# A change to a kernel

A Trainium2 kernel in raw Bass. Each change is traced through the code before it is run; then its result is given, and at the end why.

## The inputs

From the reference program:

~~~python
D_MODEL = 1024
BATCH = 1
SEQ = 256
DEPTH = 1
GRID_W = 64
CTX_LEN = 256
ATT_HEADS = 16
ATT_KV_HEADS = 4
ATT_HEAD_DIM = 64
ATT_GROUP = ATT_HEADS // ATT_KV_HEADS
WINDOW = 128
ATT_BLOCK = 128
ROPE_BASE = 10000.0
ATT_SCALE = ATT_HEAD_DIM ** -0.5
ML_HEADS = 4
ML_QK_DIM = 128
ML_V_DIM = 256
ML_CHUNK = 128
D_FF = 2816
CONV_W = 3
EPS = 1e-6
NEG_INF = -1e30
ATT_Q_W = ATT_HEADS * ATT_HEAD_DIM
ATT_KV_W = ATT_KV_HEADS * ATT_HEAD_DIM
ML_QK_W = ML_HEADS * ML_QK_DIM
ML_V_W = ML_HEADS * ML_V_DIM
ML_GATE_W = 2 * 2 * ML_HEADS
IN_SPLITS = (ATT_Q_W, ATT_KV_W, ATT_KV_W, ML_QK_W, ML_QK_W, ML_V_W, ML_V_W, ML_GATE_W, D_MODEL, D_MODEL)
IN_W = ATT_Q_W + 2 * ATT_KV_W + 2 * ML_QK_W + 2 * ML_V_W + ML_GATE_W + 2 * D_MODEL
DEPTH_2 = 2
HEAD_DIM = 64
H_FOX = 8
H_SB = 8
N_HEADS = H_FOX + H_SB
MIX_WIDTH = N_HEADS * HEAD_DIM
ATTN_IN = 3 * MIX_WIDTH + H_FOX
CONV_WIDTH = D_MODEL
CONV_K = 3
FFN_CONV_K = 3
Q_BLOCK = 128
N_ATTN = (DEPTH_2 + 1) // 2
def setup_inputs(seed=0):
    out = dict(first_inputs(seed))
    for name, value in second_inputs(seed + 1).items():
        if name != "x":
            out[name + "_2"] = value
    return out
def setup_inputs(seed=0):
    import zlib
    import numpy as np
    out = dict(_drawn_inputs(seed))
    spreads = {}
    factors = {'norm1_w': 8.0,
     'q_norm_w': 8.0,
     'k_norm_w': 8.0,
     'attn_sink': 8.0,
     'ml_norm_w': 25.28,
     'norm2_w': 7.335,
     'conv_b': 7.72,
     'attn_norm_2': 2.929,
     'fox_q_gain_2': 23.746,
     'fox_k_gain_2': 8.0,
     'sb_q_gain_2': 39.201,
     'sb_k_gain_2': 35.077,
     'conv_norm_2': 8.0,
     'ffn_norm_2': 8.0}
    for name, (base, spread) in spreads.items():
        noise = np.random.default_rng([zlib.crc32(name.encode()), seed]).standard_normal(out[name].shape)
        drawn = base * np.exp(spread * noise) if base else spread * noise
        out[name] = jnp.asarray(drawn.astype(out[name].dtype))
    for name, factor in factors.items():
        out[name] = (out[name] * factor).astype(out[name].dtype)
    return out
~~~

## The kernel

This version passes the check below. Parts that the changes do not touch are left out, as marked.

~~~python
import concourse.bass as bass
from concourse import mybir
from contextlib import ExitStack
import numpy as np
P = 128
D = 1024
KC = D // P
T = 256
HD = 64
FF = 2816
NF = FF // P
RING = 6
# ... lines 13 to 75 left out
C_KEEP = 514
C1_MASKB, C1_MF, C1_MB, C1_COS, C1_SIN, C1_ROT = 0, 0, 128, 384, 640, 896
C1_N = 1024
# ... lines 79 to 91 left out
A_KT, A_QT, A_V, A_AK, A_AV, A_AQ, A_MO, A_WORK = 0, 2048, 3072, 7184, 8208, 9232, 11280, 13328
# ... lines 93 to 96 left out
def build(nc, xc_d, ccol_d, params_d, const_d, const1_d, const2_d, wgate_d, wf_d, stream_d, out_d):
# ... lines 98 to 100 left out
    with ctx:
        def sb(name, shape, dt=f32):
            return ctx.enter_context(nc.sbuf_tensor(name, shape, dt))
        def sem(name):
            return ctx.enter_context(nc.semaphore(name))
        raw = sb("raw", [P, RING, 1024])
        whi = sb("whi", [P, RING, 1024], f32r)
        wlo = sb("wlo", [P, RING, 1024], f32r)
        X = sb("X", [P, KC, 2 * T])
        H = sb("H", [P, 4 * KC * T], f32r)
        Hh, Hl = (H[:, 2 * KC * T * i:2 * KC * T * (i + 1)].rearrange("p (k n) -> p k n", k=KC) for i in range(2))
# ... lines 112 to 114 left out
        dh = sb("dh", [P, 2, T], f32r)
        dl = sb("dl", [P, 2, T], f32r)
        AR = sb("arena", [P, A_END])
        K0 = sb("k0", [P, C_KEEP])
        KX = sb("kx", [P, C1_N])
        PR = sb("params", [P, N_PARAMS])
        MOD = sb("mod", [P, KC, 2, 2])
        MODB = sb("modb", [P, 4 * KC])
        SC = sb("sc", [P, 2 * KC])
# ... lines 124 to 130 stand in the diff
        maskA = K0[:, C_MASKA:C_MASKA + P]
        def pr(name, a=0, b=None, rows=slice(None)):
            lo, hi = PC[name]
            return PR[rows, lo + a:(hi if b is None else lo + b)]
        def ar(at, n, rows=slice(None)):
            return AR[rows, at:at + n]
        kT = ar(A_KT, 2048).rearrange("p (h t) -> p h t", h=4)
        qT = ar(A_QT, 1024).rearrange("p (h t) -> p h t", h=4)
# ... lines 139 to 146 left out
        identm, maskm = dh[:, 0, 0:P], [dh[:, 0, P:2 * P], dh[:, 1, 0:P]]
# ... lines 148 to 160 left out
        uT = sb("uT", [P, 4, 36])
        emT = sb("emT", [P, 2, 36])
        mden = SM[:, 192:196]
        rows_read = SM[:, 340:341]
# ... lines 165 to 173 left out
        selv = K0[:, C_SELV:C_SELV + 2]
# ... lines 175 to 177 left out
        c_across = ar(A_MO + 4 * T, D)
        ROWJ = sb("junk", [P, T], mybir.dt.bfloat16)
# ... lines 180 to 195 left out
        def wait_rest(eng, s):
            eng.wait_ge(rest_done[BY_VECTOR[s]], REST_COUNT[s])
        S = {n: sem(n) for n in (
            "silu_c", "half_out", "bias1", "shift_hi", "vh_done", "vl_done", "rc_ps", "c_clear", "blank", "wg_clear", "wg_put", "sq_ready", "sq_sum", "y0_done", "hh_done", "wg_hi", "evac_a", "gate_act", "em_done", "qk_sq",
            "row_act", "ctx_exp", "lat_exp", "ml_sq", "ml_act", "att_exp", "sink_act", "recip_out", "sig_done", "t_hi",
            "down_hi", "centre", "silu_done", "f_act", "sb_l", "sb_w", "fox_exp", "t2_hi", "cu_c", "mix_t",
            "x_ready", "half_sum", "x_unit", "x_unit_pool", "b_scale", "newton", "h32_done", "hl_done", "small", "mod_ready", "evac_v", "gate_add",
            "rows_ready", "em_arg", "ut_ready", "rq_done", "arg_done", "pmul_done", "comb_done",
# ... lines 204 to 210 stand in the diff
        block = ctx.enter_context(nc.Block())
        LOOPS = {f: FFN_LOOPS for f in FFN_STARTS}
        @block.sync
        def _(sp):
            def load(r, m=None):
                if r >= RING:
                    kind, n = STREAM[r - RING]
                    if kind == "mod" and n < MOD_FIRST:
# ... lines 219 to 231 left out
            while r < len(STREAM):
# ... lines 233 to 238 left out
                else:
                    load(r)
                    if r == RAW_OF_MOD[MOD_FIRST - 1]:
                        sp.dma_start(K0[:, C_MASKA:C_KEEP], const_d[:, C_MASKA:C_KEEP]).then_inc(s_k0b, 16)
                        sp.dma_start(PR[:, P_EARLY:N_PARAMS], params_d[:, P_EARLY:N_PARAMS]).then_inc(s_par2, 16)
                    if r == RAW_OF_W[N_MK + 2]:
                        sp.dma_start(KX[:, :], const1_d).then_inc(s_kx, 16)
# ... lines 246 to 252 left out
        def _(pool):
            pool.memset(NG[:, :, :], 0.0).then_inc(S["blank"], 1)
            pool.memset(c_cols, 0.0).then_inc(S["c_clear"], 1)
            pool.dma_start(K0[:, 0:C_MASKA], const_d[:, 0:C_MASKA]).then_inc(s_k0, 16)
# ... lines 257 to 259 left out
            def rest(s, m=None):
                pool.wait_ge(hi_done, s + 1 if m is None else s + 1 + RING * m)
                slot, rslot = s % RING, RAW_OF_W[s] % RING
                pool.tensor_tensor(wlo[:, slot, :], raw[:, rslot, :], whi[:, slot, :].bitcast(f32),
                                   ALU.subtract).then_inc(rest_done[0], 1)
            pool.wait_ge(S["wg_hi"], 1)
            pool.tensor_tensor(wgl[:, :, :].rearrange("p k n -> p (k n)"), wg_raw,
                               wgh[:, :, :].rearrange("p k n -> p (k n)").bitcast(f32), ALU.subtract)\
# ... lines 268 to 282 left out
            while s < S_END:
# ... lines 284 to 290 left out
                else:
                    if s == S_ATT2:
                        pool.wait_ge(S["att_out"], 8)
                        pool.wait_ge(S["x_ready"], 8)
                        pool.dma_start(KX[:, 0:C2_N], const2_d).then_inc(s_kx2, 16)
# ... lines 296 to 300 left out
                    if s == MV_ONES_AT:
                        pool.wait_ge(S["hl_done"], 16)
                        pool.memset(mV[:, :, :, T:V_COLS], 1.0).then_inc(S["v_ones"], 1)
# ... lines 304 to 345 left out
        def held_pair(first, n, i):
            if first == S_BRANCH and i == n - 1:
                return Hl[:, 2, T:2 * T], Hl[:, 3, T:2 * T]
            if first == S_BRANCH or i < n - 2:
                return dh[:, i % 2, :], dl[:, i % 2, :]
# ... lines 351 to 360 left out
        LAT = [(0, 0, 0, 256, KX[:, C1_MF:C1_MF + 256]), (0, 1, 128, 128, KX[:, C1_MF:C1_MF + 128]),
               (1, 0, 0, 128, KX[:, C1_MB + 128:C1_MB + 256]), (1, 1, 0, 256, KX[:, C1_MB:C1_MB + 256])]
        LAT_AT = [0, 256, 384, 512]
        def p_lat(h):
            return work[:, 768 * (h % 2):768 * (h % 2) + 768]
        def p_ctx(h):
            return work[:, 1536 + 1024 * (h % 2):2560 + 1024 * (h % 2)].rearrange("p (d n) -> p d n", d=2)
        a_P = [work[:, 512 * i:512 * i + 512] for i in range(3)] + [ar(A_QT, 512)]
        a_PT = [x.rearrange("p (h k q n) -> p h k q n", h=2, k=4, q=2) for x in (ar(A_MO, 2048), work[:, 1536:3584])]
# ... lines 370 to 377 stand in the diff
        lf, b0, uu_ps = PS[:, 3, :], PS[:, 3, :], PS[:, 2, :]
        q2 = ar(0, 4096).rearrange("p (b t) -> p b t", b=16)
        v2 = ar(4096, 2048).rearrange("p (t n) -> p t n", t=2)
        sbL = [ar(8192 + 384 * i, 384) for i in range(2)]
        sbS = [ar(8960 + 384 * i, 384) for i in range(2)]
        sbB = [ar(9728 + 384 * i, 384) for i in range(2)]
        sbW = [ar(a, 384) for a in (10496, 10880, 6144, 6528)]
# ... lines 385 to 390 left out
        wfh = sb("wfh", [P, KC, 8], f32r)
        wfl = sb("wfl", [P, KC, 8], f32r)
# ... lines 393 to 397 left out
        cfk, cfq, selr = dh[:, 0, :], dh[:, 1, :], dl[:, 0, 0:8]
        identr, maskr = dl[:, 1, 0:P], dl[:, 1, P:T]
        foxnm, foxsum, foxinv = SM[:, 292:308], SM[:, 308:324], SM[:, 324:340]
        FOX_Q = (slice(0, P), slice(P, P + T))
# ... lines 402 to 405 left out
        tri = KX[:, C2_TRI:C2_TRI + 128]
        strict = KX[:, C2_MS:C2_MS + 384]
# ... lines 408 to 428 left out
        def _(pe):
            def mm3(out, lh, ll, rh, rl, start, stop):
                pe.matmul(out, lh, rh, start=start, stop=False, skip_group_check=True)
                pe.matmul(out, lh, rl, start=False, stop=False, skip_group_check=True)
                return pe.matmul(out, ll, rh, start=False, stop=stop, skip_group_check=True)
            def w(s, k):
                return whi[:, s % RING, k * P:(k + 1) * P], wlo[:, s % RING, k * P:(k + 1) * P]
            def product_t(s, out, c0, n, norm=None, att=False):
                for k in range(KC):
# ... lines 438 to 441 left out
                    hi, lo = (Hh, Hl) if s < S_FFN1 else (Uh, Ul) if s < S_ATT2 else (Fh, Fl)
# ... lines 443 to 448 left out
            def product_halves(s, bank):
                for k in range(KC):
                    wh_, wl_ = w(s, k)
                    pe.matmul(PS[:, bank, :], wh_, F[:, k, :, :].rearrange("p h n -> p (h n)"),
                              start=k == 0, stop=False, skip_group_check=True)
                    mm = pe.matmul(PS[:, bank, T:2 * T], wl_, Fh[:, k, :], start=False, stop=k == KC - 1,
                                   skip_group_check=True)
                    if k == KC - 1:
                        mm.then_inc(blk_done, 1)
            def product_n(s, width, k0, at, hi=Hh, lo=Hl):
                for c in range(D // width):
                    k = k0 + c
                    wide = min(width, 512)
                    for half in range(width // wide):
                        cols = slice(width * c + wide * half, width * c + wide * half + wide)
                        wh_, wl_ = whi[:, s % RING, cols], wlo[:, s % RING, cols]
                        for tt, (out, first) in at(half):
                            tok = slice(tt * P, tt * P + P)
                            pe.matmul(out, hi[:, k, tok], wh_, start=k == 0 and first, stop=False,
                                      skip_group_check=True)
                            pe.matmul(out, lo[:, k, tok], wh_, start=False, stop=False, skip_group_check=True)
                            mm = pe.matmul(out, hi[:, k, tok], wl_, start=False, stop=k == KC - 1,
                                           skip_group_check=True)
# ... lines 472 to 487 left out
            def sumsq(n, i):
                pe.wait_ge(S["sq_sum"], 4 * n + i + 1 + (3 if n > 2 else 0))
                mm = pe.matmul(ss_out(n), ones, sq[:, 2 * i, 0:T], start=i == 0, stop=i == KC // 2 - 1,
                               skip_group_check=True)
# ... lines 492 to 515 left out
            def key_part(q, k):
                wait_rest(pe, q)
                if q >= 2 and k == 0:
                    pe.wait_ge(S["c_across"], 1)
# ... lines 520 to 525 left out
            def square_sums(lo, hi):
                for i in range(lo, hi):
                    pe.wait_ge(S["sq_sum"], i + 1)
                    mm = pe.matmul(PS[:, 1, :], ones, sq[:, 2 * i, :], start=i == 0, stop=i == KC // 2 - 1,
                                   skip_group_check=True)
                    if i == KC // 2 - 1:
                        mm.then_inc(S["ss_ready"], 1)
            pe.wait_ge(S["blank"], 1)
# ... lines 534 to 588 left out
            def rotate(i):
# ... lines 590 to 592 left out
                if i >= 2:
                    pe.wait_ge(S["rot_fin"], i - 1)
# ... lines 595 to 597 left out
            for q in range(N_MK, 28):
# ... lines 599 to 601 left out
                if q == 10:
                    pe.wait_ge(S["rows_ready"], 1)
                    pe.wait_ge(S["em_done"], 1)
                    for tt in range(4):
                        pe.transpose(PS[:, 2, 36 * tt:36 * tt + 36], uu[0:36, P * tt:P * tt + P], ident[0:36, 0:36])
                    for tt in range(2):
                        mm = pe.transpose(PS[:, 2, 144 + 36 * tt:180 + 36 * tt], NG[0:36, 1, P * tt:P * tt + P],
                                          ident[0:36, 0:36])
# ... lines 610 to 623 left out
            def decay_rows(h):
# ... lines 625 to 627 left out
                else:
                    pe.wait_ge(S["decay_split"], 1)
                for d in range(2):
                    r = 32 * d + h
                    mm = pe.matmul(PS[:, 1, T * d:T * d + T], decay_of[:, r:r + 1].broadcast_to((100, P)),
                                   decay, start=True, stop=True)
                mm.then_inc(S["bc_done"], 1)
            def ml_scores(h):
                if h >= 1:
                    pe.wait_ge(S["pmul_done"], 6 * h)
                else:
                    pe.wait_ge(S["rot_fin"], 10)
# ... lines 640 to 643 left out
            def ml_values(h):
                pe.wait_ge(S["pmul_done"], 6 * h + 6)
                if h == 0:
                    pe.wait_ge(S["v_ones"], 1)
                if h >= 1:
                    pe.wait_ge(S["comb_done"], 7 * h)
                for d in range(2):
                    for tt in range(2):
                        parts = [(2 + c, p_ctx(h)[:, d, T * c + P * tt:T * c + P * tt + P]) for c in range(2)]
                        for (pd, st, t0, width, _), at in zip(LAT, LAT_AT):
                            if pd == d and t0 <= P * tt < t0 + width:
                                parts.append((st, p_lat(h)[:, at + P * tt - t0:at + P * tt - t0 + P]))
                        if d == 1 and tt == 1:
                            parts = [x for x in parts if x[0] != 0]
                        for i, (st, prob) in enumerate(parts):
                            a, z = i == 0, i == len(parts) - 1
                            mm = pe.matmul(PS[:, 4 + 2 * d + tt, 0:V_COLS], prob, mV[:, st, h, :], start=a, stop=z)
                mm.then_inc(S["pv_done"], 1)
            wait_evacuated(pe, MO - 1)
            for h in range(5):
# ... lines 664 to 671 left out
                if h == 1:
                    pe.wait_ge(S["rows_read"], 1)
# ... lines 674 to 677 left out
            def ml_transposes(i):
                pe.wait_ge(S["comb_done"], 28)
                pe.wait_ge(S["ml_norm"], 5)
                if i >= 2:
                    pe.wait_ge(S["t_lo"], i - 1)
                for tt in range(2):
                    mm = pe.transpose(PS[:, 6 + i % 2, P * tt:P * tt + P],
                                      mlN[:, 4 * tt + i // 2, P * (i % 2):P * (i % 2) + P], ident)
                mm.then_inc(S["t_ps"], 1)
            def spread_first(i):
                if i >= 2:
# ... lines 689 to 702 stand in the diff
                gp_job(GA + i)
                spread_first(i + 2)
                if i >= 1:
                    ml_transposes(i - 1)
            def att_scores(st):
                b, _, qt = unit(2 * st)
                if st == 0:
                    pe.wait_ge(S["qk_fin"], 10)
# ... lines 711 to 717 left out
                for half in range(2):
                    rows = slice(HD * half, HD * half + HD)
                    pe.matmul(PS[:, banks[half], :], aqT[rows, b, P * qt:P * qt + P], akT[rows, b // 4, :],
                              start=True, stop=False, skip_group_check=True)
                cols = slice(P, 2 * P) if qt == 0 else slice(0, P)
                for half in range(2):
                    pe.matmul(PS[:, banks[half], cols], identm, maskm[qt], start=False, stop=True,
                              skip_group_check=True).then_inc(S["sc_done"], 1)
            def att_transposes(st):
                for half in range(2):
# ... lines 728 to 731 left out
                    for kt in range(4):
                        mm = pe.transpose(PS[:, 4 + half, P * kt:P * kt + P], a_P[u % 4][:, P * kt:P * kt + P], ident)
                    mm.then_inc(S["tr_done"], 1)
            def att_values(b):
# ... lines 736 to 738 left out
                for kt in range(4):
                    for half in range(2):
                        kv = 2 * (b // 4) + half
                        mm = pe.matmul(PS[HD * half:HD * half + HD, 6, 0:T], avN[:, kt, HD * kv:HD * kv + HD],
                                       a_PT[b % 2][:, half, kt, :, :].rearrange("p q n -> p (q n)"),
                                       start=kt == 0, stop=kt == 3, skip_group_check=True)
                mm.then_inc(S["av_done"], 1)
            def att_recips(b):
                pe.wait_ge(S["recip"], b + 1)
                for qt in range(2):
                    for half in range(2):
                        u = 4 * b + 2 * qt + half
                        mm = pe.matmul(PS[HD * half:HD * half + HD, 6, T + P * qt:T + P * qt + P],
                                       rinv[:, u:u + 1].broadcast_to((P, HD)), ident, start=True, stop=True,
                                       skip_group_check=True)
# ... lines 754 to 833 left out
            def head_sums(i):
# ... lines 835 to 837 left out
                if g >= 2 and b == 0:
                    pe.wait_ge(S["heads_split"], g - 1)
                pe.matmul(PS[0:8, g % 2, 0:T], K0[:, C_SELQ + 16 * b:C_SELQ + 16 * b + 8], sqr2[i % 2],
                          start=b == 0, stop=b == 3).then_inc(S["st_done"], 1)
            def spread_rstd(i):
                g, b = i // 4, i % 4
                pe.wait_ge(S["heads_split"], 1 + g)
                pe.wait_ge(S["heads_ready"], 4)
# ... lines 846 to 881 left out
            def sb_scores(h):
                rows, b = half_of(h)
# ... lines 884 to 889 left out
            def sb_later(h):
# ... lines 891 to 894 left out
                pe.matmul(PS[:, bank, P:T], ones, sbS[h % 2][:, T:T + P], start=False, stop=True,
                          skip_group_check=True)
                pe.matmul(PS[:, bank, T:T + P], tri, sbS[h % 2][:, T:T + P], start=False, stop=True,
                          skip_group_check=True).then_inc(S["r_done"], 1)
# ... lines 899 to 916 left out
            def fox_scores(h):
                rows, b = half_of(h)
                bank = 2 + h % 2
                pe.wait_ge(S["qk_fin"], 10 + 8 + 2 * b + 2)
                if h < 2:
                    pe.wait_ge(S["sb_arg"], 7 + h)
                    pe.wait_ge(S["cf_ready"], 4)
                    pe.wait_ge(S["heads_ready"], 8)
                else:
                    pe.wait_ge(S["fox_exp"], 2 * h - 2)
                sel = selr[:, h:h + 1]
                for qt, cols in enumerate(FOX_Q):
                    n = P * (qt + 1)
                    out = PS[:, bank, cols]
                    pe.matmul(out, sel.broadcast_to((P, P)), cfk[:, 0:n], start=True, stop=False,
                              skip_group_check=True)
                    pe.matmul(out, cfq[:, P * qt:P * qt + P], sel.broadcast_to((P, n)), start=False, stop=False,
                              skip_group_check=True)
                    pe.matmul(PS[:, bank, cols.stop - P:cols.stop], identr, maskr, start=False, stop=False,
                              skip_group_check=True)
                    pe.matmul(out, q2[rows, 8 + 2 * b, P * qt:P * qt + P], q2[rows, 9 + 2 * b, 0:n],
                              start=False, stop=True, skip_group_check=True).then_inc(S["fs_done"], 1)
# ... lines 939 to 948 left out
            def fox_values(b):
# ... lines 950 to 955 left out
                for half in range(2):
                    v = slice(HD * (2 * b + half), HD * (2 * b + half) + HD)
                    mm = pe.matmul(PS[HD * half:HD * half + HD, bank, P:T], v2[:, 1, v],
                                   f_PT[(2 * b + half) % 4][:, T:T + P], start=False, stop=True,
                                   skip_group_check=True)
# ... lines 961 to 1044 left out
        def _(act):
# ... lines 1046 to 1097 left out
            act.activation(c_across, PS[:, 2:4, :].rearrange("p b n -> p (b n)"), ACT.Copy)\
               .then_inc(S["c_across"], 1)
# ... lines 1100 to 1153 left out
            for q in range(N_MK, 28):
                evac(q, upto=q + 3 + (q == 7) if q < 8 else None)
                if q == 7:
                    act.wait_ge(S["em_arg"], 1)
                    act.activation(NG[0:36, 1, :], NG[0:36, 1, :], ACT.Exp).then_inc(S["em_done"], 1)
                    act.activation(decay, K0[0:100, 0:T], ACT.Copy, scale=0.0).then_inc(S["decay_clear"], 1)
                    act.activation(decay_of, K0[0:100, 0:36], ACT.Copy, scale=0.0).then_inc(S["decay_clear"], 1)
                    act.wait_ge(S["decay_clear"], 2)
                    for rows in (slice(0, 36), slice(64, 100)):
                        act.activation(decay_of[rows, :], ident[rows, rows], ACT.Copy).then_inc(S["decay_hi"], 1)
                    act.activation(decay[0:36, :], NG[0:36, 0, :], ACT.Copy).then_inc(S["decay_hi"], 1)
# ... lines 1165 to 1171 left out
            for h in range(5):
# ... lines 1173 to 1188 left out
                if h >= 1:
                    act.wait_ge(S["comb_done"], 7 * h)
                    for tt in range(2):
                        if h > 1 or tt > 0:
                            act.wait_ge(S["ml_sq"], 2 * (h - 1) + tt)
                        act.activation(ROWJ[:, :], mlN[:, 4 * tt + h - 1, :], ACT.Square,
                                       accum_out=mss[:, 4 * tt + h - 1:4 * tt + h]).then_inc(S["ml_sq"], 1)
# ... lines 1196 to 1202 left out
            for i in range(KC + 1):
                if i < KC:
                    evac(GA + i)
                if i >= 1:
                    j = i - 1
                    act.wait_ge(S["ml_m32"], j + 1)
                    act.activation(Hh[:, j, T:2 * T], PS[:, 6 + j % 2, 0:T], ACT.Copy).then_inc(S["t_hi"], 1)
# ... lines 1210 to 1230 left out
            for i in range(KC):
                act.wait_ge(S["att_out"], i + 1)
                act.activation(Hh[:, i, 0:T], attT[:, i, :], ACT.Copy).then_inc(S["t_hi"], 1)
            act.preload_act_table_set("sigmoid_and_others")
            act.activation(ar(A_V + 2048, 2048), ar(A_V + 2048, 2048), ACT.Sigmoid).then_inc(S["sig_done"], 1)
            for i in range(KC):
# ... lines 1237 to 1241 left out
                if i == KC - 1:
                    act.wait_ge(S["modb_done"], 1)
# ... lines 1244 to 1334 left out
            def heads_hi(g):
                act.wait_ge(S["rq_done"], 3 + g)
                act.activation(head_rows[g][0:8, :], PS[0:8, g % 2, T:2 * T], ACT.Copy).then_inc(S["heads_hi"], 1)
            splits_upto(S_ATT2 + KC + RING - 3)
            act.wait_ge(blk_done, S_ATT2 + 6)
            for out in (*head_rows, *spread2):
                act.activation(out, K0[0:40, 0:T], ACT.Copy, scale=0.0).then_inc(S["heads_clear"], 1)
            splits_upto(S_ATT2 + KC + RING - 2)
            act.wait_ge(S["heads_clear"], 6)
            for i in range(2):
                for at in (0, 32):
                    heads = slice(at + 4 * i, at + 4 * i + 4)
                    act.activation(spread2[i][at:at + 8, :].rearrange("r (h d) -> r h d", d=HD),
                                   ident[at:at + 8, heads].unsqueeze(2).broadcast_to((8, 4, HD)), ACT.Copy)\
                       .then_inc(S["heads_ready"], 1)
            splits_upto(S_ATT2 + KC + RING - 1)
            def fox_operands():
                for out in (cfk, cfq, selr):
                    act.activation(out, K0[:, 0:out.shape[1]], ACT.Copy, scale=0.0).then_inc(S["heads_clear"], 1)
                act.activation(identr, ident, ACT.Copy).then_inc(S["heads_ready"], 1)
                act.activation(maskr, maskA, ACT.Copy).then_inc(S["heads_ready"], 1)
                act.wait_ge(S["heads_clear"], 9)
                for rows in (slice(0, 8), slice(32, 40)):
                    act.activation(selr[rows, :], ident[rows, rows], ACT.Copy).then_inc(S["heads_ready"], 1)
# ... lines 1359 to 1459 left out
        def _(dve):
            chain = [0]
            def link(ins):
                chain[0] += 1
                ins.then_inc(S["v_chain"], 1)
                dve.wait_ge(S["v_chain"], chain[0])
# ... lines 1466 to 1496 left out
            def first_norm():
# ... lines 1498 to 1517 left out
                for k in range(KC):
# ... lines 1519 to 1529 left out
                    for v in range(2):
# ... lines 1531 to 1533 left out
                        dve.tensor_tensor(Hl[:, k, v * T:v * T + T], PS[:, 5, T * v:T * v + T],
                                          Hh[:, k, v * T:v * T + T].bitcast(f32), ALU.subtract)\
# ... lines 1536 to 1538 left out
                    if k == 3:
                        dve.wait_ge(S["c_across"], 1)
# ... lines 1541 to 1546 left out
            dve.tensor_scalar(gt[0:GATE_P], PS[0:GATE_P, 4, :], pr("gateb", rows=slice(0, GATE_P)), None, ALU.add)\
               .then_inc(S["gate_add"], 1)
            link(dve.memset(on, 1.0))
            link(dve.memset(bb, 0.0))
            link(dve.memset(gg, 0.0))
# ... lines 1552 to 1554 left out
            fl = slice(64, GATE_P)
            link(dve.scalar_tensor_tensor(lf[fl], gt[fl], 0.0, gl[fl], ALU.min, ALU.subtract))
            def both_orders(out, src, row0, op1, start):
                f, b = slice(row0, row0 + 4), slice(row0 + 32, row0 + 36)
                link(dve.tensor_tensor_scan(out[f, T:2 * T], on[f, 0:T], src[f, T:2 * T], start, ALU.mult, op1))
                link(dve.tensor_tensor_scan(out[b, 2 * T - 1:T - 1:-1], on[b, 0:T], src[b, 2 * T - 1:T - 1:-1], start,
                                            ALU.mult, op1))
                link(dve.tensor_tensor_scan(out[f, 0:T], on[f, 0:T], src[f, 0:T], out[f, 2 * T - 1:2 * T],
                                            ALU.mult, op1))
                link(dve.tensor_tensor_scan(out[b, T - 1::-1], on[b, 0:T], src[b, T - 1::-1], out[b, T:T + 1],
# ... lines 1565 to 1568 left out
            link(dve.tensor_copy(b0[0:36], bb[fl]))
            link(dve.tensor_tensor(uu_ps[0:36], gt[0:36], b0[0:36], ALU.subtract))
            dve.tensor_tensor(uu[0:36], gt[0:36], b0[0:36], ALU.subtract).then_inc(S["rows_ready"], 1)
# ... lines 1572 to 1574 left out
            link(dve.tensor_scalar(NG[0:36, 0, :], gg[0:36, 0:T], -1.0, None, ALU.mult))
            dve.tensor_tensor(NG[0:36, 1, :], NG[0:36, 0, :], b0[0:36, 0:T], ALU.subtract).then_inc(S["em_arg"], 1)
            gains_of_queries()
            def evac(q):
                kind, bank = W_IN_JOBS[q], gp_bank[q]
                if kind == "mv" and q in (MV_A, MV_B):
                    dve.wait_ge(blk_done, q + 1)
                    for tt in range(2, 4):
                        two = slice(0, 2) if q == MV_A else slice(2, 4)
                        dve.tensor_copy(mV[:, tt, two, 0:T], PS[:, 4 + tt, :].rearrange("p (h n) -> p h n", h=2))\
# ... lines 1585 to 1602 left out
            def rotated(i):
                x = akT[:, i, 0:T] if i < 2 else aqT[:, i - 2, :]
                dve.wait_ge(S["rot_done"], i + 1)
                link(dve.tensor_tensor(PS[:, 2 + i % 2, 0:T], PS[:, 2 + i % 2, 0:T], sin, ALU.mult))
                dve.tensor_tensor(x, PS[:, 2 + i % 2, 0:T], turned_cos[i % 4], ALU.add).then_inc(S["rot_fin"], 1)
            for q in range(MO):
                evac(q)
                late_mods(mods_upto(q + MOD_LEAD))
                if q == 11:
                    dve.wait_ge(S["u_t"], 1)
                    link(dve.tensor_copy(uT[:, :, :].rearrange("p t r -> p (t r)"), PS[:, 2, 0:144]))
                    dve.tensor_copy(emT[:, :, :].rearrange("p t r -> p (t r)"), PS[:, 2, 144:216])\
                       .then_inc(S["ut_ready"], 1)
                if q == AV + 1:
                    dve.wait_ge(S["decay_hi"], 3)
                    dve.tensor_tensor(decay[64:100, :], NG[0:36, 0, :], decay[0:36, :].bitcast(f32), ALU.subtract)\
                       .then_inc(S["decay_split"], 1)
                if q == AQ:
                    rotated(0)
                    rotated(1)
# ... lines 1623 to 1632 stand in the diff
                    dve.wait_ge(S["st_done"], 2 if i == 0 else 10)
                    dve.wait_ge(S["row_act"], 2 * i + 1)
                    link(dve.tensor_scalar(ROWS[0:rows, at:at + n], PS[0:rows, bank, 0:n], 1.0 / HD, EPS,
                                           ALU.mult, ALU.add))
                dve.memset(rows_read, 0.0).then_inc(S["rows_read"], 1)
            def row_norms():
                for i, (rows, bank, n, at) in enumerate(ROW_SETS):
                    r, y, t = ROWS[0:rows, at:at + n], row_y(i)[0:rows], work[0:rows, 768:768 + n]
                    dve.wait_ge(S["row_act"], 2 * i + 2)
                    link(dve.scalar_tensor_tensor(t, r, -0.5, y, ALU.mult, ALU.mult))
                    link(dve.tensor_tensor(t, t, y, ALU.mult))
                    dve.scalar_tensor_tensor(r, t, 1.5, y, ALU.add, ALU.mult).then_inc(S["rq_done"], 1)
                    dve.wait_ge(S["rq_done"], i + 1)
            def combine(h):
# ... lines 1647 to 1656 left out
                for tt in range(2):
                    dve.tensor_scalar(mlN[:, 4 * tt + h, :], PS[:, 4 + tt, 0:T], mden[:, tt:tt + 1], None,
                                      ALU.mult).then_inc(S["comb_done"], 1)
                for tt in range(2):
                    dve.wait_ge(S["comb_done"], 7 * h + 4 + tt)
                    dve.scalar_tensor_tensor(mlN[:, 4 * tt + h, :], PS[:, 6 + tt, 0:T],
                                             mden[:, 2 + tt:3 + tt], mlN[:, 4 * tt + h, :], ALU.mult, ALU.add)\
                       .then_inc(S["comb_done"], 1)
            for h in range(5):
                if h < 4:
# ... lines 1667 to 1669 left out
                    for (d, st, t0, width, mask), at in zip(LAT, LAT_AT):
                        r = 32 * d + h
                        link(dve.tensor_scalar(p_lat(h)[:, at:at + width],
# ... lines 1673 to 1682 left out
                           .then_inc(S["pmul_done"], 1)
                    dve.wait_ge(S["lat_exp"], h + 1)
                    for (d, st, t0, width, mask), at in zip(LAT, LAT_AT):
                        dve.tensor_tensor(p_lat(h)[:, at:at + width], p_lat(h)[:, at:at + width],
                                          PS[:, 2, T * st + t0:T * st + t0 + width], ALU.mult)\
                           .then_inc(S["pmul_done"], 1)
                if h == 2:
                    for out, src in ((identm, ident), (maskm[0], maskA), (maskm[1], KX[:, C1_MASKB:C1_MASKB + P])):
# ... lines 1691 to 1699 stand in the diff
            dve.tensor_tensor(MODB[:, :], MODB[:, :], pr("b_mod", 2 * KC, 6 * KC), ALU.add).then_inc(S["modb_done"], 1)
            def ml_norms():
                dve.wait_ge(S["ml_sq"], 8)
                newton(ms_v, ms_y, ms_t, ms_r, mss, 1.0 / T, S["ml_norm"], lambda x: dve.wait_ge(S["ml_act"], x))
                dve.wait_ge(S["ml_norm"], 1)
                for g in range(4):
                    dve.tensor_tensor(mlN[:, 2 * g:2 * g + 2, :], mlN[:, 2 * g:2 * g + 2, :],
                                      ms_r[:, 2 * g:2 * g + 2].unsqueeze(2).broadcast_to((P, 2, T)), ALU.mult)\
                       .then_inc(S["ml_norm"], 1)
            def ml_operand(j):
# ... lines 1710 to 1715 left out
                if j >= 1:
                    w_ = j - 1
                    dve.wait_ge(S["t_hi"], w_ + 1)
                    dve.tensor_tensor(Hl[:, w_, T:2 * T], PS[:, 6 + w_ % 2, 0:T], Hh[:, w_, T:2 * T].bitcast(f32),
                                      ALU.subtract).then_inc(S["t_lo"], 1)
            for i in range(10):
# ... lines 1722 to 1725 left out
                dve.wait_ge(S["rstd_bc"], i + 1)
# ... lines 1727 to 1732 left out
            for st in range(STEPS + 3):
# ... lines 1734 to 1741 left out
                if 1 <= st <= STEPS:
# ... lines 1743 to 1750 left out
                    if qt == 1:
                        four = slice(4 * b, 4 * b + 4)
# ... lines 1753 to 1763 left out
            for i in range(KC):
                dve.wait_ge(S["t_hi"], KC + i + 1)
                dve.wait_ge(S["att_out"], i + 1)
                dve.tensor_tensor(Hl[:, i, 0:T], attT[:, i, :], Hh[:, i, 0:T].bitcast(f32), ALU.subtract)\
# ... lines 1768 to 1773 left out
            for i in range(KC):
# ... lines 1775 to 1783 left out
                dve.tensor_tensor(lo, pm, hi.bitcast(f32), ALU.subtract).then_inc(S["down_lo"], 1)
                if i == 1:
                    dve.wait_ge(S["modb_done"], 1)
                    dve.scalar_tensor_tensor(sc2, MODB[:, 16:24], 1.0, pr("norm2"), ALU.add, ALU.mult)\
                       .then_inc(S["small"], 1)
                if i == 2:
                    taps_in = pr("cw0").rearrange("p (i n) -> p i n", n=8)
                    link(dve.tensor_copy(taps1[:, :, 0:8], taps_in))
# ... lines 1792 to 1817 left out
            def add_and_norm_late(n, last, scale, gate=None):
# ... lines 1819 to 1821 left out
                for k in range(KC + 1):
# ... lines 1823 to 1830 left out
                    if k >= 1:
# ... lines 1832 to 1835 left out
                        dve.scalar_tensor_tensor(lo, X[:, w_, 0:T], scale(w_), hi.bitcast(f32),
                                                 ALU.mult, ALU.subtract).then_inc(S["hl_done"], 1)
# ... lines 1838 to 1843 left out
            def ffn(f):
# ... lines 1845 to 1848 left out
                def rest(s, m=None):
                    dve.wait_ge(hi_done, s + 1 if m is None else s + 1 + RING * m)
                    dve.tensor_tensor(wlo[:, s % RING, :], raw[:, RAW_OF_W[s] % RING, :],
                                      whi[:, s % RING, :].bitcast(f32), ALU.subtract).then_inc(rest_done[1], 1)
                def step(i, m=None):
# ... lines 1854 to 1858 left out
                    for j in range(2):
# ... lines 1860 to 1878 left out
                        if f == S_FFN1:
                            parts = ((0, T, 0), (0, T, 2))
                        else:
                            parts = ((1, T, 0), (2, T, 0))
# ... lines 1883 to 1895 left out
                    dve.tensor_tensor(lo, h, hi.bitcast(f32), ALU.subtract).then_inc(S["down_lo"], 1)
# ... lines 1897 to 1937 left out
            for u in range(KC + 1):
# ... lines 1939 to 1943 left out
                if u >= 1:
                    dve.wait_ge(S["hh_done"], HU[2] + u)
                    dve.tensor_tensor(Fl[:, u - 1, :], PS[:, 1 + (u - 1) % 3, 0:T], Fh[:, u - 1, :].bitcast(f32),
                                      ALU.subtract).then_inc(S["hl_done"], 1)
            dve.tensor_copy(n_r[:, 0:T], PS[:, 0, T:2 * T]).then_inc(S["small"], 1)
            def row_rstd(g):
                dve.wait_ge(S["st_done"], 10 + 4 * g + 4)
                r = PS[0:8, g % 2, T:2 * T]
                newton(rr2[1][0:8, :], r, fr[2][0:8, :], r, PS[0:8, g % 2, 0:T],
                       1.0 / HD, S["rq_done"], lambda x: dve.wait_ge(S["row_act"], 4 + 2 * g + 2))
                dve.wait_ge(S["rq_done"], 3 + g)
            def heads_lo(g):
                dve.wait_ge(S["heads_hi"], 1 + g)
                r = PS[0:8, g % 2, T:2 * T]
                dve.tensor_tensor(head_rows[g][32:40, :], r, head_rows[g][0:8, :].bitcast(f32), ALU.subtract)\
                   .then_inc(S["heads_split"], 1)
# ... lines 1960 to 1964 left out
            def forget_part(n):
# ... lines 1966 to 1975 left out
                else:
                    rows_r, src = ((cfk, fr[4]), (cfq, fr[3]))[n - 3]
                    dve.wait_ge(S["cf_ready"], 2)
                    dve.wait_ge(S["heads_clear"], 9)
# ... lines 1980 to 1982 left out
            def sb_terms(h):
# ... lines 1984 to 1990 left out
                dve.scalar_tensor_tensor(lb, z, 0.0, L, ALU.min, ALU.subtract).then_inc(S["sb_sp"], 1)
# ... lines 1992 to 2005 left out
            def out_lo(n):
                dve.wait_ge(S["t2_hi"], n + 1)
                hi, lo = out_rows(n)
                dve.tensor_tensor(lo, PS[:, 6 + n % 2, 0:T], hi.bitcast(f32), ALU.subtract).then_inc(S["t2_lo"], 1)
# ... lines 2010 to 2096 left out
            for i in range(KC):
# ... lines 2098 to 2116 left out
                dve.tensor_tensor(lo, b_, hi.bitcast(f32), ALU.subtract).then_inc(S["down_lo"], 1)
# ... lines 2118 to 2137 left out
def layout(inp):
# ... lines 2139 to 2152 left out
    first = w_mod[:, 0:2 * D].reshape(2, 4, P, 2, KC, P).transpose(4, 0, 2, 1, 3, 5).reshape(2 * KC, P, D)
    mod = np.concatenate([first, w_mod[:, 2 * D:].T.reshape(4 * KC, P, D)])
    rows = np.concatenate([np.arange(HD * h, HD * h + HD) for h in order])
# ... lines 2156 to 2177 left out
    for d in range(2):
        for g in range(2):
            to = 64 * g + 32 * d
# ... lines 2181 to 2204 left out
        for at, half in enumerate(halves):
# ... lines 2206 to 2260 left out
~~~

## The check

Each version is built for the chip and then run in the instruction-level simulator with its race detector on. The run must end, and the outputs must be finite and agree with the reference within bounds. A version can fail by a data race, a semaphore race, a deadlock, NaN or inf, wrong values, a read of memory that it has not written, or a refusal by the build. The simulator fills memory that was never written with NaN and refuses most reads of bytes that still belong to an earlier tile.

## Change 1, to the kernel above

~~~diff
--- before.py
+++ after.py
@@ -124,7 +124,6 @@
         SM = sb("sm", [P, 352])
         ROWS = sb("rows", [P, 768])
         NG = sb("ng", [P, 2, T])
-        spr = NG[:, :, :].rearrange("p a t -> p (a t)")
         PS = ctx.enter_context(nc.psum_tensor("ps", [P, 8, 512], f32))
         ident = K0[:, C_IDENT:C_IDENT + P]
         ones = K0[:, C_ONES:C_ONES + P]
@@ -204,7 +203,7 @@
             "ml_norm", "qk_fin", "mask_ready", "att_max", "pt_done", "sink_sum", "recip", "att_out", "ml_m32", "t_lo",
             "mix_y", "down_lo", "scaled", "conv", "h_ff", "cw_copy", "f_add", "cf_ready", "sb_sp", "sb_spm",
             "sb_arg", "sb_wm", "fox_max", "fox_pt", "fox_even", "t2_lo", "mix_cu", "fin", "wg_lo",
-            "spread_ready", "decay_clear", "decay_hi", "decay_split", "heads_clear", "heads_ready", "heads_hi", "heads_split", "v_chain", "v_ones", "rot_fin", "rows_read", "c_across", "modb_done",
+            "spread_ready", "rows_split", "decay_clear", "decay_hi", "decay_split", "heads_clear", "heads_ready", "heads_hi", "heads_split", "v_chain", "v_ones", "rot_fin", "rows_read", "c_across", "modb_done",
             "c_bc", "mod_t", "mod_copy", "ss_ready", "gates_ps", "u_t", "st_done", "bc_done", "qk_done", "pv_done", "rot_done", "rstd_bc", "sc_done",
             "tr_done", "av_done", "recip_bc", "t_ps", "gates2_ps", "fin_bc", "z_done", "r_done", "sbv_done", "fs_done",
             "ft_done", "fv_done", "sums_out")}
@@ -370,8 +369,10 @@
         a_R = ar(A_QT + 512, T)
         a_N = [ROWS[:, 0:512], NG[:, :, :].rearrange("p a t -> p (a t)")]
         turned_cos = [work[:, 1024 + 256 * i:1280 + 256 * i] for i in range(4)]
+        key_rows, query_rows = Hh[0:36, 0:2, T:2 * T], Hh[0:48, 7, T:2 * T]
+        spread_tables = Hl[0:48, 3:7, T:2 * T]
         def spread_of(rows, b):
-            return KX[0:rows, C1_COS + P * b:C1_COS + P * b + P] if b < 5 else spr[0:rows, P * (b - 5):P * (b - 4)]
+            return spread_tables[0:rows, b // 2, P * (b % 2):P * (b % 2) + P]
         decay, decay_of = dl[0:100, 0, :], dl[0:100, 1, 0:36]
         sqr = [work[:, 0:512], work[:, 512:1024]]
         gt, gl, gg, bb, on, uu = (work[:, 512 * i:512 * i + 512] for i in range(6))
@@ -689,14 +690,13 @@
                     pe.wait_ge(S["qk_fin"], i - 1)
                 else:
                     pe.wait_ge(S["spread_ready"], 2)
-                    pe.wait_ge(S["rq_done"], 2)
+                    pe.wait_ge(S["rows_split"], 2)
                 if i < 2:
-                    rows, sel, n = ROWS[0:4, 256:768], spread_of(4, i), 2 * T
+                    mm = pe.matmul(PS[:, 2 + i, :].rearrange("p (a t) -> p a t", a=2), spread_of(36, i), key_rows,
+                                   start=True, stop=True)
                 else:
-                    b = i - 2
-                    rows, sel, n = ROWS[0:16, 0:256], spread_of(16, b), T
-                pe.matmul(PS[:, 2 + i % 2, 0:n], sel, rows,
-                          start=True, stop=True).then_inc(S["rstd_bc"], 1)
+                    mm = pe.matmul(PS[:, 2 + i % 2, 0:T], spread_of(48, i - 2), query_rows, start=True, stop=True)
+                mm.then_inc(S["rstd_bc"], 1)
             spread_first(0)
             spread_first(1)
             for i in range(KC):
@@ -1623,10 +1623,24 @@
                 if q > AQ:
                     rotated(q - AQ + 1)
             rotated(9)
-            def make_spread(to, first, blocks, n=16):
-                dve.tensor_copy(to[0:n, 0:P * blocks].rearrange("r (h d) -> r h d", d=HD),
-                                ident[0:n, 2 * first:2 * first + 2 * blocks].unsqueeze(2)
-                                .broadcast_to((n, 2 * blocks, HD))).then_inc(S["spread_ready"], 1)
+            def make_spread():
+                blank = K0[0:48, 0:T].unsqueeze(1)
+                link(dve.tensor_scalar(spread_tables, blank.broadcast_to((48, 4, T)), 0.0, None, ALU.mult))
+                for rows in (slice(0, 16), slice(32, 48)):
+                    dve.tensor_copy(spread_tables[rows, :, :].rearrange("r a (h d) -> r a h d", d=HD),
+                                    ident[rows, rows].rearrange("r (a h) -> r a h", h=4).unsqueeze(3)
+                                    .broadcast_to((16, 4, 4, HD))).then_inc(S["spread_ready"], 1)
+            def row_splits():
+                keys = ROWS[0:4, 256:768].rearrange("r (a t) -> r a t", a=2)
+                link(dve.tensor_scalar(Hh[0:48, 0:2, T:2 * T], K0[0:48, 0:2 * T].rearrange("r (a t) -> r a t", a=2),
+                                       0.0, None, ALU.mult))
+                link(dve.tensor_scalar(query_rows, K0[0:48, 0:T], 0.0, None, ALU.mult))
+                link(dve.tensor_copy(key_rows[0:4, :, :], keys))
+                link(dve.tensor_copy(query_rows[0:16, :], ROWS[0:16, 0:T]))
+                dve.tensor_tensor(key_rows[32:36, :, :], keys, key_rows[0:4, :, :].bitcast(f32), ALU.subtract)\
+                   .then_inc(S["rows_split"], 1)
+                dve.tensor_tensor(query_rows[32:48, :], ROWS[0:16, 0:T], query_rows[0:16, :].bitcast(f32), ALU.subtract)\
+                   .then_inc(S["rows_split"], 1)
             ROW_SETS = ((4, 7, 2 * T, 256), (16, 6, T, 0))
             def row_means():
                 for i, (rows, bank, n, at) in enumerate(ROW_SETS):
@@ -1691,9 +1705,9 @@
                         dve.tensor_copy(out, src).then_inc(S["mask_ready"], 1)
                 if h == 0:
                     row_norms()
-                    make_spread(KX[:, C1_COS:C1_N], 0, 5)
-                if h == 3:
-                    make_spread(spr, 5, 3)
+                    row_splits()
+                if h == 4:
+                    make_spread()
                 if h >= 1:
                     combine(h - 1)
             dve.wait_ge(mod_sum, MOD_LATE)
~~~

### Trace

1. The hunks in order:
   - `spr`, a view of NG, goes away.
   - Semaphore `rows_split` is added.
   - `key_rows` is `Hh[0:36, 0:2, T:2T]`, `query_rows` is `Hh[0:48, 7, T:2T]`, and `spread_tables` is `Hl[0:48, 3:7, T:2T]`. `spread_of` now indexes the tables.
   - In PE `spread_first`, the wait on `rq_done` 2 becomes `rows_split` 2. Operands become f32r with K = 36 or 48, writing PSUM banks 2 and 3.
   - On DVE, `make_spread` is rewritten and `row_splits` is new.
   - The calls become `row_splits()` at h == 0 and one `make_spread()` at h == 4.

2. Do the tables pick the right heads? The copy writes `ident[rows, rows]` as [16, 4, 4], broadcast to [16, 4, 4, 64]. Row r is therefore 1 in slab r//4, columns 64*(r%4) onward. Block b reads slab b//2, columns 128*(b%2) onward, which holds heads 2b and 2b+1.
   - b = 0 gives heads 0 and 1. b = 3 gives slab 1, columns 128 to 255, heads 6 and 7. b = 7 gives slab 3, heads 14 and 15.
   - The old source was `ident[0:n, 2 * first:...]`, the same mapping. The second copy takes ident[32:48, 32:48], the same 16x16 identity, so rows 32 to 47 repeat it.

3. Does the contraction restore the full value? Query rows 0..15 hold the rounded value, rows 32..47 hold the remainder, and rows 16..31 are zero in both operands. Keys use K = 36: rows 0..3 high, 32..35 low. Rows 4..31 of `key_rows` come from the clear over `Hh[0:48, 0:2, T:2T]`. Table rows 4..15 do not reach the columns of blocks 0 and 1 anyway. The sum is high plus low for each head, so precision holds although the product moves from f32 to f32r.

4. Shapes and legality. The key matmul writes `PS[:, 2 + i, :]` as [128, 2, 256], 512 fp32, one bank. Its moving operand is [36, 2, 256] and its stationary operand is [36, 128]. Both start at partition 0 and both are f32r.
   - The remainder subtractions read ROWS from partition 0 and `key_rows[0:4]` or `query_rows[0:16]` from partition 0. The two SBUF inputs share a quadrant, which avoids the hang the Trainium skill's VectorE page describes. Outputs start at 32.
   - The table copy has three free dims, the count that ACT's copies into `spread2` show before merging plus one. The PSUM/SBUF operand layout holds four step pairs.

5. Same-engine hazards on DVE. The skill's VectorE page says that the DRAIN does not make a read-after-write safe. `row_norms` ends each set with `dve.wait_ge(S["rq_done"], i + 1)`, so ROWS is complete. Both clears and both high copies go through `link`, which waits on `v_chain`. The two remainder instructions then read settled data. In `make_spread` the clear is linked before the two copies, and those write disjoint partitions.

6. Semaphore counts. `spread_ready` gets one increment for each of two row groups, total 2, and PE waits for 2. `rows_split` gets 2, and PE waits for 2. Each has a single producing engine. The lost `rq_done` wait is covered, because DVE waits on `rq_done` 1 and 2 before it issues the splits.

7. Does PE still need Hh columns T:2T when DVE overwrites them at h == 0, or Hl columns T:2T at h == 4? The values product uses `tok = slice(tt * P, tt * P + P)`, and context is tt 2 and 3 (`mV[:, tt, ...]` for MV_A and MV_B). Output gate MO fills 2048 columns, eight blocks of T, so it needs only 0:T. The GA jobs already run beside ACT's writes of `Hh[:, j, T:2 * T]`, so they do not read that half either. DVE reaches h == 0 after `rotated(9)`, which waits for `rot_done` 10. The skill's TensorE page says matmuls complete in program order, so the earlier context products are finished. This closes on the printed lines, though bodies of some jobs are left out.

8. Does ACT overwrite the rows too early? ACT writes `Hh[:, j, T:2T]` after `ml_m32` j+1, which depends on the operand of `ml_transposes(j)`. PE issues `spread_first(i + 2)` and then `ml_transposes(i - 1)`.
   - Slabs 0 and 1 (`key_rows`) are read by spreads 0 and 1. Transpose 0 comes after spread 3.
   - Slab 7 (`query_rows`) is read last by spread 9, at i = 7. Transpose 7 comes later still.

9. Does DVE overwrite the tables too early? `Hl[:, w_, T:2 * T]` is written after `t_hi` w_+1, hence after transpose w_, which is issued at i = w_+1 behind spread w_+3.
   - Slab w_ = 3 holds blocks 0 and 1: key spreads 0, 1 and query spreads 2, 3. Transpose 3 follows spread 6.
   - Slab 4 holds blocks 2, 3 (spreads 4, 5), behind which come spread 7 and transpose 4.
   - Slab 5: spreads 6, 7; transpose 5 follows spread 8.
   - Slab 6: spreads 8, 9; transpose 6 follows spread 9 at i = 7. The tightest case holds by issue order on one in-order engine.

10. Later use of `Hl[:, 3, T:2T]` by `held_pair` belongs to the S_BRANCH stage, after these reads. The freed KX cosine area and NG only lose writers. `a_N[1]` still owns NG.

11. Could the move to h == 4 cause deadlock or loosen banks 2 and 3? `make_spread` comes before `combine(3)` and waits only on its own chain. PE reaches `spread_first(0)` after its h loop. The second `spread_ready` now follows DVE's h == 3 PSUM reads just as before, so the banks are no less protected.

12. Are the cleared values finite and loaded? `K0[0:48, 0:2 * T]` spans columns 0..511 of 514, thus the part from C_MASKA that a later DMA (`s_k0b`) loads. Masks are finite, as they pass through a matmul, so times 0.0 gives zero. The DMA is issued back at the mod weights. DVE already read `maskA` at h == 2 with no wait beside it; its wait for `s_k0b` lies in left-out lines, and whether it precedes h == 0 is not printed. Nothing printed shows it absent.

13. No printed line yields a fault. The riskiest new accesses are the K0 clear source and the Hl tables, the latter closed by spread 9 preceding `ml_transposes(6)`. The forecast is a pass, with residual doubt on the unseen `s_k0b` wait and on hidden users of the context half.

Verdict before the run: it passes the check (chance of passing: 80 in 100).

### Result

The version passed the check. It also gave the right result on a Trainium2 chip.

## Why change 1 passed

A near version was refused by the build:

~~~text
AssertionError: ran out of SBUF while allocating tensor wfl (dt.float32r[128, 8, 8]); need 256B, have 0B (base=229344, top=229344)
  line 2270, in kernel: build(nc, *args, out)
  line 393, in build: wfl = sb("wfl", [P, KC, 8], f32r)
  line 103, in sb: return ctx.enter_context(nc.sbuf_tensor(name, shape, dt))
~~~

From that version to this one (the hunks that bear on the fault; 3 others are left out):

~~~diff
--- before.py
+++ after.py
@@ -125,5 +125,4 @@
         ROWS = sb("rows", [P, 768])
         NG = sb("ng", [P, 2, T])
-        rows_sel = sb("rows_sel", [P, P + 16], f32r)
         PS = ctx.enter_context(nc.psum_tensor("ps", [P, 8, 512], f32))
         ident = K0[:, C_IDENT:C_IDENT + P]
@@ -371,7 +370,8 @@
         a_N = [ROWS[:, 0:512], NG[:, :, :].rearrange("p a t -> p (a t)")]
         turned_cos = [work[:, 1024 + 256 * i:1280 + 256 * i] for i in range(4)]
-        key_rows = dl[0:36, :, :].rearrange("p a t -> p (a t)")
-        query_rows = [dh[0:48, 1, P:2 * P], rows_sel[0:48, 0:P]]
-        sel_row = rows_sel[0:48, P:P + 16]
+        key_rows, query_rows = Hh[0:36, 0:2, T:2 * T], Hh[0:48, 7, T:2 * T]
+        spread_tables = Hl[0:48, 3:7, T:2 * T]
+        def spread_of(rows, b):
+            return spread_tables[0:rows, b // 2, P * (b % 2):P * (b % 2) + P]
         decay, decay_of = dl[0:100, 0, :], dl[0:100, 1, 0:36]
         sqr = [work[:, 0:512], work[:, 512:1024]]
~~~

Two things could break it most easily: space, and the lifetime of the borrowed columns. The near version's message stops at `wfl`: `need 256B, have 0B`, with base and top both 229344. Of the printed lines that differ, only `rows_sel = sb("rows_sel", [P, P + 16], f32r)` allocates: 144 columns of 4 bytes, 576 bytes per partition. This version makes `key_rows`, `query_rows` and `spread_tables` views of `Hh` and `Hl`, so no buffer is added. Returning 576 bytes covers the 256 for `wfl`. The deciding rule comes from the message: an allocation must fit below `top`. That top is 32 bytes under 224 KiB. The SBUF page gives about 208 KiB usable after a 16 KiB DMA scratch; the message does not show whether its addresses already count that scratch.

Borrowing is sound because `spread_first(i + 2)` is issued before `ml_transposes(i - 1)`. Spreads 8 and 9 read `Hl` slab 6. Spread 9 goes out at i = 7, ahead of `ml_transposes(6)`. DVE writes that slab only after `t_hi` 7, which ACT raises after `ml_m32` 7. The TensorE page says matmuls complete in program order. Clears and high copies pass through `link`, and `rows_split` 2 and `spread_ready` 2 gate the first read.

The trace in hindsight. The forecast was right. Steps 8 and 9 decided it, by ordering the borrowed slabs against their next writers. Step 12 rests on left-out lines for the `s_k0b` wait, step 7 on job bodies not printed, and step 8 on how `ml_m32` follows the transposes, also not printed. The clean run settles these for the simulator: no race, NaN or wrong value appeared, and the chip's result was right too. The trace never states the space effect, which is the near version's failure; it only notes that the new names are slices. It names no second fault.

To carry over. When a change needs extra operands in a kernel whose SBUF is nearly full, count the bytes of every new `sb` call. If dead columns of an existing buffer are borrowed instead, check for each slab that its last read is complete before its next write; issue order shows this when, as on PE here, the read and the later matmul or transpose whose increment allows the write are on one in-order engine.
